# A change to a kernel

A Trainium2 kernel in Tile. Each change is traced through the code before it is run; then its result is given, and at the end why.

## The inputs

From the reference program:

~~~python
D_MODEL = 1024
BATCH = 1
SEQ = 1024
DEPTH = 2
N_MIXERS = 2
N_MLA_LAYERS = (DEPTH + 1) // 2
N_DIL_LAYERS = DEPTH // 2
MLA_HEADS = 16
MLA_NOPE = 64
MLA_ROPE = 32
MLA_QK = MLA_NOPE + MLA_ROPE
MLA_V = 64
Q_LORA = 3 * D_MODEL // 8
KV_LORA = D_MODEL // 4
MLA_IN = Q_LORA + KV_LORA + MLA_ROPE
ROPE_THETA = 10000.0
Q_BLOCK = 128
DIL_GROUPS = ((128, 1), (512, 4), (2048, 16))
N_DIL_GROUPS = len(DIL_GROUPS)
DIL_HEADS = 16
DIL_HEAD_DIM = 64
DIL_IN = N_DIL_GROUPS * 3 * DIL_HEADS * DIL_HEAD_DIM
N_BUCKETS = 32
MAX_DISTANCE = 1024
D_FF = 4 * D_MODEL
N_MOD = 6
EPS = 1e-6
kernel_name = "hybrid_mla_dilated_encoder"
_drawn_inputs = setup_inputs
def setup_inputs(seed: int = 0) -> dict:
    key = jax.random.key(seed)
    ks = jax.random.split(key, 24)
    f32 = jnp.float32
    nrm = lambda k, shape, s: jax.random.normal(k, shape, f32) * s
    gain = lambda k, shape: 1.0 + 0.05 * jax.random.normal(k, shape, f32)
    D = D_MODEL
    return {
        "x": nrm(ks[0], (BATCH, SEQ, D), 1.0),
        "c": nrm(ks[1], (BATCH, D), 1.0),
        "positions": jnp.broadcast_to(jnp.arange(SEQ, dtype=jnp.int32), (BATCH, SEQ)),
        "ada_w": nrm(ks[2], (DEPTH, D, N_MOD * D), 0.5 * D ** -0.5),
        "ada_b": nrm(ks[3], (DEPTH, N_MOD * D), 0.02),
        "norm_mix": gain(ks[4], (DEPTH, D)),
        "norm_mlp": gain(ks[5], (DEPTH, D)),
        "mlp_w1": nrm(ks[6], (DEPTH, D, D_FF), D ** -0.5),
        "mlp_w2": nrm(ks[7], (DEPTH, D_FF, D), D_FF ** -0.5),
        "mla_w_in": nrm(ks[8], (N_MLA_LAYERS, D, MLA_IN), D ** -0.5),
        "mla_g_qa": gain(ks[9], (N_MLA_LAYERS, Q_LORA)),
        "mla_w_qb": nrm(ks[10], (N_MLA_LAYERS, Q_LORA, MLA_HEADS * MLA_QK), Q_LORA ** -0.5),
        "mla_g_kva": gain(ks[11], (N_MLA_LAYERS, KV_LORA)),
        "mla_w_kvb": nrm(ks[12], (N_MLA_LAYERS, KV_LORA, MLA_HEADS * (MLA_NOPE + MLA_V)), KV_LORA ** -0.5),
        "mla_g_q": gain(ks[13], (N_MLA_LAYERS, MLA_QK)),
        "mla_g_k": gain(ks[14], (N_MLA_LAYERS, MLA_QK)),
        "mla_w_o": nrm(ks[15], (N_MLA_LAYERS, MLA_HEADS * MLA_V, D), (MLA_HEADS * MLA_V) ** -0.5),
        "dil_w_in": nrm(ks[16], (N_DIL_LAYERS, D, DIL_IN), D ** -0.5),
        "dil_g_q": gain(ks[17], (N_DIL_LAYERS, N_DIL_GROUPS, DIL_HEAD_DIM)),
        "dil_g_k": gain(ks[18], (N_DIL_LAYERS, N_DIL_GROUPS, DIL_HEAD_DIM)),
        "dil_w_o": nrm(ks[19], (N_DIL_LAYERS, DIL_HEADS * DIL_HEAD_DIM, D), (DIL_HEADS * DIL_HEAD_DIM) ** -0.5),
        "rel_bias": nrm(ks[20], (N_BUCKETS, N_DIL_GROUPS * DIL_HEADS), 0.3),
    }
def setup_inputs(seed=0):
    import zlib
    import numpy as np
    out = dict(_drawn_inputs(seed))
    spreads = {}
    factors = {'norm_mix': 8.0,
     'mla_g_qa': 8.0,
     'mla_w_qb': 2.748,
     'mla_g_kva': 8.0,
     'mla_g_q': 8.0,
     'mla_g_k': 8.0,
     'dil_g_q': 8.0,
     'dil_g_k': 8.0,
     'rel_bias': 5.849}
    for name, (base, spread) in spreads.items():
        noise = np.random.default_rng([zlib.crc32(name.encode()), seed]).standard_normal(out[name].shape)
        drawn = base * np.exp(spread * noise) if base else spread * noise
        out[name] = jnp.asarray(drawn.astype(out[name].dtype))
    for name, factor in factors.items():
        out[name] = (out[name] * factor).astype(out[name].dtype)
    return out
~~~

## The kernel

This version passes the check below. Parts that the changes do not touch are left out, as marked.

~~~python
import math
from contextlib import ExitStack
from fractions import Fraction
import concourse.bass as bass
import concourse.tile as tile
from concourse import mybir
from concourse.masks import make_identity
F32 = mybir.dt.float32
F32R = mybir.dt.float32r
F16 = mybir.dt.float16
BF16 = mybir.dt.bfloat16
I32 = mybir.dt.int32
# ... lines 13 to 15 left out
PSUM = bass.MemoryType.PSUM
DRAM = bass.MemoryType.DRAM
P = 128
D = 1024
S = 1024
NT = 8
ND = 8
EPS = 1e-6
H = 16
# ... lines 25 to 32 left out
TURN = "0.15915494309189533576888376337251436203445964574045644874766734405889679763422653509011380276625308595607"
# ... lines 34 to 55 stand in the diff
        self.n += 1
        return f"{s}_{self.n}"
    def G(self, name, shape=(P, 1024), dt=F32R):
        return self.gp.tile(list(shape), dt, tag="g", name=self.nm(name))
    def T(self, name, shape=(P, 512), dt=F32, tag="t2"):
        return self.tp.tile(list(shape), dt, tag=tag, name=self.nm(name))
    def sm(self, name, n, dt=F32, bufs=6):
        return self.sp.tile([P, n], dt, tag=f"s{n}", bufs=bufs, name=self.nm(name))
    def C(self, name, shape, dt=F32):
        return self.cp.tile(list(shape), dt, tag=name, name=name)
    def M(self, name, shape, dt=F32):
        return self.mp.tile(list(shape), dt, tag=name, name=name)
    def setup(self):
        nc, a = self.nc, self.a
        nc.scalar.preload_act_table_set("natural_log_exp_and_others")
        self.ident = self.C("ident", [P, P])
# ... lines 72 to 77 stand in the diff
        nc = self.nc
# ... lines 79 to 82 left out
        nc.scalar.activation(l, ms, AF.Ln, bias=self.eps)
# ... lines 84 to 89 left out
    def split(self, hi, lo, src, lo_eng=None):
        nc = self.nc
        nc.scalar.activation(hi, src, AF.Copy)
        (lo_eng or nc.vector).tensor_tensor(lo, src, hi.bitcast(F32), op=ALU.subtract)
    def consts(self, psp):
# ... lines 95 to 102 left out
        ps = psp.tile([P, 512], F32, tag="b1", name=self.nm("psc"))
        nc.tensor.transpose(ps[:, 0:128], rows, self.ident)
        nc.tensor.transpose(ps[:, 128:133], rows2[0:5, :], self.ident[0:5, 0:5])
        self.colc = self.C("colc", [P, 136])
# ... lines 107 to 111 left out
        nc.vector.tensor_scalar(e, e, 1.0, None, op0=ALU.add)
# ... lines 113 to 155 stand in the diff
        ms = self.sm("xms", 4)
        for i in range(4):
            junk = self.G("xj", dt=F32)
            nc.scalar.activation(junk, xs[half * 4 + i], AF.Square, scale=1.0 / 32.0, accum_out=ms[:, i : i + 1])
        r = self.rstd(ms, 4, "xr")
        out = []
        for i in range(4):
            g = self.G("xh", dt=F32)
# ... lines 164 to 182 stand in the diff
        mm(out, lh, rl, start=False, stop=False)
        mm(out, ll, rh, start=False, stop=last)
    def load(self, src, shape, name, dt=F32, alloc=None):
        g = (alloc or self.G)(name, shape, dt)
        self.nc.sync.dma_start(out=g, in_=src)
        return g
    def wsplit(self, src, shape, name, row=None, gain=None, alloc=None):
        nc = self.nc
        raw = self.load(src, shape, name + "r")
        hi, lo = ((alloc or self.G)(name + k, shape) for k in "hl")
        if row is not None:
            nc.gpsimd.tensor_tensor(raw, raw, row, op=ALU.mult)
        if gain is not None:
            nc.scalar.activation(hi, raw, AF.Copy, scale=gain)
            nc.vector.scalar_tensor_tensor(lo, raw, gain, hi.bitcast(F32), op0=ALU.mult, op1=ALU.subtract)
        else:
            self.split(hi, lo, raw)
        return hi, lo
# ... lines 201 to 203 left out
        pos = self.M("posc", [P, 8], I32)
# ... lines 205 to 214 left out
        ang, a1, a2, acc, pr, t, it = mk("ang"), mk("a1", F32R), mk("a2"), mk("acc"), mk("pr"), mk("itf"), mk("it", I32)
        tt(v3(ang), posf.unsqueeze(2).broadcast_to([P, 8, 16]), inv.unsqueeze(1).broadcast_to([P, 8, 16]), op=ALU.mult)
# ... lines 217 to 255 left out
    def rope(self, eng, out, x, t, n, name):
# ... lines 257 to 264 left out
        u = self.mp.tile([P, n, 16], F32, tag="rp", bufs=3, name=self.nm(name + "u2"))
        w = self.mp.tile([P, n, 16], F32, tag="rp", bufs=3, name=self.nm(name + "w2"))
# ... lines 267 to 286 stand in the diff
                    nc.scalar.activation(junk[:, 0:384], ps[:, 0, 0:384], AF.Square, scale=QL ** -0.5,
# ... lines 288 to 296 left out
                for c in range(5):
                    pt = psp.tile([P, 512], F32, tag="b1", name=self.nm("pslt"))
                    for i in range(4):
                        nc.tensor.transpose(pt[:, i * P : (i + 1) * P], lats[i][:, c * P : (c + 1) * P], self.ident)
                    sl = slice(half * 512, half * 512 + 512)
                    self.split(latT[0][c][:, sl], latT[1][c][:, sl], pt)
# ... lines 303 to 309 stand in the diff
        gk = self.M("gk", [P, QK])
        nc.sync.dma_start(out=gq, in_=a["mla_g_q"].broadcast_to([P, QK]))
# ... lines 312 to 319 left out
        with tc.tile_pool(name="psB", bufs=2, space=PSUM, reuse_waits="tile") as psp:
# ... lines 321 to 371 left out
        OT, OTs, heads = [], [], {}
        with tc.tile_pool(name="psC", bufs=2, space=PSUM, reuse_waits="tile") as psp:
# ... lines 374 to 410 left out
                    u["ps"] = psp.tile([P, 1024], F32, tag="s", name=self.nm("pss"))
# ... lines 412 to 417 left out
                    nc.vector.tensor_reduce(m, u["ps"], op=ALU.min, axis=AX.X)
# ... lines 419 to 437 left out
                    avs[h] = psp.tile([P, 2, 256], F32, tag="av", bufs=1, name=self.nm("pav"))
# ... lines 439 to 461 left out
            for n in range(N + 13):
# ... lines 463 to 468 left out
                    transp(us[(n - 5) // 4], (n - 5) % 4)
# ... lines 470 to 476 stand in the diff
        for t in range(NT):
            x = (self.G if xg else self.X)("x", dt=F32)
            for p0, n, src in xsrc(t):
                nc.sync.dma_start(out=x[p0 : p0 + n, :], in_=src)
# ... lines 481 to 486 stand in the diff
                    ks = slice(b * 512, (b + 1) * 512)
                    for d in range(ND):
                        self.mm3(ps[:, ks], OTs[d][0][:, ts], OTs[d][1][:, ts], wo[d][0][:, ks], wo[d][1][:, ks],
                                 d == 0, d == ND - 1)
                y = self.G("y", dt=F32)
# ... lines 492 to 498 stand in the diff
            def up(c):
                w1 = [self.wsplit(a["mlp_w1"][l, g * 512 : (g + 1) * 512, c * 256 : (c + 1) * 256]
                                  .rearrange("(d p) f -> p d f", p=P), (P, 4, 256), "w1") for g in range(2)]
                us = [[self.X(f"u{k}") for k in range(2)] for _ in range(2)]
                for half in range(2):
                    for f in range(2):
                        ps = psp.tile([P, 512], F32, tag="u", bufs=3, name=self.nm("psu"))
                        fs = slice(f * P, (f + 1) * P)
# ... lines 507 to 513 stand in the diff
                        nc.vector.tensor_tensor(r, r, r, op=ALU.mult)
                        hs = slice(half * 512, (half + 1) * 512)
                        self.split(us[f][0][:, hs], us[f][1][:, hs], r)
                return us
            def down(c, us):
                w2 = [self.wsplit(a["mlp_w2"][l, (2 * c + f) * P : (2 * c + f + 1) * P, :], (P, 1024), "w2", row=gate)
                      for f in range(2)]
                for t in range(NT):
                    ts = slice(t * P, (t + 1) * P)
                    ps = psp.tile([P, 1024], F32, tag="y", name=self.nm("psy"))
                    for b in range(2):
                        ks = slice(b * 512, (b + 1) * 512)
                        for f in range(2):
                            self.mm3(ps[:, ks], us[f][0][:, ts], us[f][1][:, ts], w2[f][0][:, ks], w2[f][1][:, ks],
                                     f == 0, f == 1)
# ... lines 529 to 576 stand in the diff
            else:
                segs = [(1, 64, 0, 63), (65, 63, 1, 0)]
                nc.vector.memset(dl, 0)
# ... lines 580 to 612 stand in the diff
                    PAD = 256
                    pk = g1.tile([P, PAD + S + 512], I32, name=f"pk{g}", tag="pk")
# ... lines 615 to 626 left out
                    for t in range(NT):
# ... lines 628 to 630 left out
                        elif g == 1:
                            tok = lambda j: t // 2 + 4 * ((t % 2) * P - 64 + j)
                            q0 = t // 2 + 4 * (t % 2) * P
                            pq = pos[:, q0 : q0 + 4 * 127 + 1 : 4].unsqueeze(1)
                        else:
# ... lines 636 to 642 stand in the diff
                                nc.vector.tensor_tensor(
                                    dl.rearrange("p k (r l) -> p k r l", r=2),
                                    key.unsqueeze(2).unsqueeze(3).broadcast_to([P, 8, 2, 64]),
                                    pq.broadcast_to([P, 8, 2, 64]), op=ALU.subtract)
# ... lines 647 to 656 stand in the diff
                                    nc.tensor.matmul(ps[:, kb].rearrange("p h q -> p (h q)"), X[:, kb, :], Dm[k],
                                                     start=k == 0, stop=k == 2)
                            bt = gp.tile([P, H, 8, 4], F32, name=self.nm("gb"), tag="gb")
# ... lines 660 to 666 stand in the diff
            return [(0, P, dram[t * P : (t + 1) * P, :])]
        if g == 1:
# ... lines 669 to 680 stand in the diff
        mkp = lambda name, bufs: ctx.enter_context(tc.tile_pool(name=name, bufs=bufs, reuse_waits="tile"))
        dpool = mkp("dil", 2)
        psp = ctx.enter_context(tc.tile_pool(name="psD", bufs=8, space=PSUM, reuse_waits="tile"))
        D_ = lambda name, shape, dt, bufs: dpool.tile(list(shape), dt, tag=name, bufs=bufs, name=self.nm(name))
        PS = lambda name, dt=F32: psp.tile([P, 512], dt, tag="b", name=self.nm(name))
# ... lines 686 to 698 left out
        def weights(c0s, name):
            out = []
            for half in range(2):
                raw = self.G(name + "r", (P, 4, 256), F32)
                o = 0
                for c0, n in c0s:
                    nc.sync.dma_start(out=raw[:, :, o : o + n],
                                      in_=w_in[half * 512 : (half + 1) * 512, c0 : c0 + n].rearrange("(d p) f -> p d f", p=P))
                    o += n
                hi, lo = self.G(name + "h", (P, 4, 256)), self.G(name + "l", (P, 4, 256))
                self.split(hi, lo, raw)
                out.append((hi, lo))
# ... lines 711 to 723 stand in the diff
            r4 = r.rearrange("p (i e) -> p i e", e=64)
            nc.scalar.activation(v4[:, :, 0:64], p4, AF.Copy)
# ... lines 726 to 728 left out
            if g == 2:
                for i in range(2):
# ... lines 731 to 740 stand in the diff
                nc.sync.dma_start(out=VS[t][64:128], in_=vst[0:64, i])
# ... lines 742 to 752 stand in the diff
            nc.scalar.activation(sq, ps, AF.Square, scale=0.125)
            nc.vector.tensor_reduce(ms, sq.rearrange("p (n e) -> p n e", e=64), op=ALU.add, axis=AX.X)
# ... lines 755 to 790 left out
        def scores(u, t):
# ... lines 792 to 798 stand in the diff
            w0 = min(max(P * t - 64, 0), S - 256)
# ... lines 800 to 805 left out
            lo, hi = span(g, t)
# ... lines 807 to 822 left out
        def ptrans(u, t, p):
            blocks = [(64, 0)] if u["g"] == 2 else [(0, 0), (128, 1)]
            ps = PS("pspt")
            n = len(blocks)
            for e in range(2):
                for c, b in blocks:
                    nc.tensor.transpose(ps[:, (n * e + b) * P : (n * e + b + 1) * P], p[:, e, c : c + P], self.ident)
            pT = D_("pT", (P, 2, 4 * P), F16, 2)
            nc.scalar.activation(pT[:, 0, 0 : 2 * n * P], ps[:, 0 : 2 * n * P], AF.Copy)
            nc.vector.tensor_tensor(pT[:, 1, 0 : 2 * n * P], ps[:, 0 : 2 * n * P], pT[:, 0, 0 : 2 * n * P], op=ALU.subtract)
            return pT
# ... lines 834 to 844 left out
            nc.vector.tensor_reduce(u["U"][:, t, :].rearrange("p (e d) -> p e d", e=2),
                                    ps[:, 0:384].rearrange("p (e k d) -> p e d k", e=2, k=3), op=ALU.add, axis=AX.X)
            if t == 7:
                finish(u)
        OTs = []
        merged = {}
        def finish(u):
# ... lines 852 to 908 left out
            hi, lo = self.G("oTh"), self.G("oTl")
# ... lines 910 to 915 left out
            if pr < 6:
                for k, x in enumerate((hi, lo)):
                    nc.sync.dma_start(out=oTd[pr, k], in_=x.bitcast(F32))
                OTs.append(None)
            else:
# ... lines 921 to 971 stand in the diff
# ... lines 972 to 974 left out
def program(tc, a):
    nc = tc.nc
# ... lines 977 to 1023 stand in the diff
# ... lines 1024 to 1027 left out
def shape_constants():
# ... lines 1029 to 1031 left out
    for i in range(32):
        if i < 16:
            lo, hi = -(th[i + 1] - 1), -th[i]
# ... lines 1035 to 1059 left out
~~~

## The check

Each version is built for the chip and then run in the instruction-level simulator with its race detector on. The run must end, and the outputs must be finite and agree with the reference within bounds. A version can fail by a data race, a semaphore race, a deadlock, NaN or inf, wrong values, a read of memory that it has not written, or a refusal by the build. The simulator fills memory that was never written with NaN and refuses most reads of bytes that still belong to an earlier tile. Tile gives a tile its slot at its first write; tiles of one tag take their slots in the order in which the code first writes them, while other ready work may be reordered; a deadlock over slots is found when the kernel is built.

## Change 1, to the kernel above

~~~diff
--- before.py
+++ after.py
@@ -34,22 +34,22 @@
 SIN = [6.283185307179272, -41.34170223990397, 81.60524914911338, -76.70584755192637, 42.058135154406145,
        -15.081487582176214, 3.6658800799569424]
 class K:
-    def __init__(self, ctx, tc, a, ng=31):
+    def __init__(self, ctx, tc, a, ng=30):
         self.ctx, self.tc, self.nc, self.a = ctx, tc, tc.nc, a
         nc = tc.nc
         self.cp = ctx.enter_context(tc.tile_pool(name="const", bufs=1))
         self.gp = ctx.enter_context(tc.tile_pool(name="gran", bufs=ng))
-        self.tp = ctx.enter_context(tc.tile_pool(name="tmp", bufs=3))
+        self.tp = ctx.enter_context(tc.tile_pool(name="tmp", bufs=4))
         self.sp = ctx.enter_context(tc.tile_pool(name="small", bufs=4))
         self.dp = ctx.enter_context(tc.tile_pool(name="scratch", bufs=1, space=DRAM))
         self.n = 0
         self.ax = None
-    def aux(self, n=16):
-        self.ax = self.tc.tile_pool(name=self.nm("aux"), bufs=n, reuse_waits="tile")
-        self.ap = self.ax.__enter__()
+    def aux(self, n=15):
+        self.ax = ExitStack()
+        self.ap = self.ax.enter_context(self.tc.tile_pool(name=self.nm("aux"), bufs=n, reuse_waits="tile"))
+        self.dap = self.ax.enter_context(self.tc.tile_pool(name=self.nm("ada"), bufs=3, reuse_waits="tile"))
     def aux_end(self):
-        self.ax.__exit__(None, None, None)
-        self.ax = None
+        self.ax.close()
     def X(self, name, shape=(P, 1024), dt=F32R):
         return self.ap.tile(list(shape), dt, tag="x", name=self.nm(name))
     def nm(self, s):
@@ -72,6 +72,8 @@
         make_identity(nc, self.ident)
         self.ones = self.C("ones", [P, P])
         nc.vector.memset(self.ones, 1.0)
+        self.mods = {}
+        self.gates = self.dp.tile([4, 1024], F32, name="gates")
         self.eps = self.C("eps", [P, 1])
         nc.vector.memset(self.eps, EPS)
     def rstd(self, ms, n, name):
@@ -113,43 +115,40 @@
         nc.vector.reciprocal(e, e)
         self.cond = self.C("cond", [P, 8])
         nc.vector.tensor_tensor(self.cond, cc, e, op=ALU.mult)
-    def ada_acc(self, l, s):
+    def ada_half(self, l, s, half, psp, tag):
         nc = self.nc
         w = self.a["ada_w"][l].rearrange("(p j) n -> p j n", j=8)
-        acc = self.G("adacc", dt=F32)
+        acc = self.dap.tile([P, 512], F32, tag="acc", bufs=2, name=self.nm("adacc"))
+        c0 = s * 1024 + half * 512
         for j in range(8):
-            g = self.G("adaw", dt=F32)
-            nc.sync.dma_start(out=g, in_=w[:, j, s * 1024 : (s + 1) * 1024])
+            g = self.dap.tile([P, 512], F32, tag="w", bufs=3, name=self.nm("adaw"))
+            nc.sync.dma_start(out=g, in_=w[:, j, c0 : c0 + 512])
             if j == 0:
                 nc.vector.tensor_scalar(acc, g, self.cond[:, 0:1], None, op0=ALU.mult)
             else:
                 nc.vector.scalar_tensor_tensor(acc, g, self.cond[:, j : j + 1], acc, op0=ALU.mult, op1=ALU.add)
-        return acc
-    def ada_col(self, l, s, psp):
-        nc = self.nc
-        acc = self.ada_acc(l, s)
-        ps = psp.tile([P, 512], F32, tag="b1", name=self.nm("psac"))
-        for d in range(ND):
+        ps = psp.tile([P, 512], F32, tag=tag, bufs=1 if tag == "m" else None, name=self.nm("psac"))
+        if s % 3 == 2:
+            row = self.T("grow")[0:1, :]
+            nc.sync.dma_start(out=row, in_=self.a["ada_b"][l : l + 1, c0 : c0 + 512])
+            nc.tensor.matmul(ps[0:1, :], self.ones[:, 0:1], acc, start=True, stop=True)
+            nc.vector.tensor_tensor(row, ps[0:1, :], row, op=ALU.add)
+            nc.sync.dma_start(out=self.gates[l * 2 + s // 3 : l * 2 + s // 3 + 1, half * 512 : half * 512 + 512], in_=row)
+            return
+        m = self.mods.setdefault((l, s), None)
+        if m is None:
+            m = self.mods[(l, s)] = self.C(f"mod{l}{s}", [P, 8])
+        for d in range(4):
             nc.tensor.matmul(ps[:, d : d + 1], acc[:, d * P : (d + 1) * P], self.ones[:, 0:1], start=True, stop=True)
-        m = self.C(f"mod{l}{s}", [P, 8])
-        nc.vector.tensor_tensor(m, ps[:, 0:8], self.colc[:, l * 48 + s * 8 : l * 48 + s * 8 + 8], op=ALU.add)
-        return m
-    def ada_mod(self, l, s, psp, gcol):
-        nc = self.nc
-        sc = self.ada_col(l, s + 1, psp)
-        sh = self.ada_col(l, s, psp)
-        nc.vector.scalar_tensor_tensor(sc, sc, 1.0, self.colc[:, gcol : gcol + 8], op0=ALU.add, op1=ALU.mult)
-        return sc, sh
-    def ada_gate(self, l, s, psp, tag="b1"):
-        nc = self.nc
-        acc = self.ada_acc(l, s)
-        br = self.G("gbrow", dt=F32)
-        nc.sync.dma_start(out=br, in_=self.a["ada_b"][l : l + 1, s * 1024 : (s + 1) * 1024].broadcast_to([P, 1024]))
-        g = self.G("gate", dt=F32)
-        for h in range(2):
-            ps = psp.tile([P, 512], F32, tag=tag, name=self.nm("psag"))
-            nc.tensor.matmul(ps, self.ones, acc[:, h * 512 : (h + 1) * 512], start=True, stop=True)
-            nc.vector.tensor_tensor(g[:, h * 512 : (h + 1) * 512], ps, br[:, h * 512 : (h + 1) * 512], op=ALU.add)
+        o = slice(half * 4, half * 4 + 4)
+        c = l * 48 + s * 8 + half * 4
+        nc.vector.tensor_tensor(m[:, o], ps[:, 0:4], self.colc[:, c : c + 4], op=ALU.add)
+        if s % 3 == 1:
+            c = (96 if s == 1 else 112) + l * 8 + half * 4
+            nc.vector.scalar_tensor_tensor(m[:, o], m[:, o], 1.0, self.colc[:, c : c + 4], op0=ALU.add, op1=ALU.mult)
+    def gate(self, l, k, alloc=None):
+        g = (alloc or self.G)("gate", dt=F32)
+        self.nc.sync.dma_start(out=g, in_=self.gates[l * 2 + k : l * 2 + k + 1, :].broadcast_to([P, 1024]))
         return g
     def xhat(self, xs, half, spill=None):
         nc = self.nc
@@ -164,19 +163,33 @@
             nc.vector.tensor_scalar(g, xs[half * 4 + i], r[:, i : i + 1], None, op0=ALU.mult)
             out.append(g)
         return out
-    def hT_half(self, xh, am, sh, psp, tag="b1"):
+    def hT_half(self, xh, mods, psp, tag, H=None, half=0, stage=None):
         nc = self.nc
-        Hh = [[self.G(f"hT{k}", [P, 2, 512]) for _ in range(4)] for k in range(2)]
+        sh, am = mods
+        if H is None:
+            Hh = [[self.G(f"hT{k}", [P, 2, 512]) for _ in range(4)] for k in range(2)]
+            at = lambda k, d: Hh[k][d // 2][:, d % 2, :]
+        else:
+            at = lambda k, d: H[k][d][:, half * 512 : (half + 1) * 512]
+        xT = []
         for d in range(ND):
             ps = psp.tile([P, 512], F32, tag=tag, name=self.nm("pst"))
             for i in range(4):
                 nc.tensor.transpose(ps[:, i * P : (i + 1) * P], xh[i][:, d * P : (d + 1) * P], self.ident)
-            t = self.T("ht")
-            nc.vector.tensor_scalar(t, ps, am[:, d : d + 1], sh[:, d : d + 1], op0=ALU.mult, op1=ALU.add)
-            self.split(Hh[0][d // 2][:, d % 2, :], Hh[1][d // 2][:, d % 2, :], t)
-        return Hh
-    def hs(self, Hh, k, d, t):
-        return Hh[t // 4][k][d // 2][:, d % 2, (t % 4) * P : (t % 4 + 1) * P]
+            if stage is not None:
+                if d % 2 == 0:
+                    xT.append(stage("xT", (P, 2, 512), F32))
+                nc.scalar.activation(xT[-1][:, d % 2, :], ps, AF.Copy)
+            else:
+                xT.append(ps)
+                self.modulate(at(0, d), at(1, d), ps, am, sh, d)
+        if stage is not None:
+            return at, xT
+        return at
+    def modulate(self, hi, lo, x, am, sh, d):
+        t = self.T("ht")
+        self.nc.vector.tensor_scalar(t, x, am[:, d : d + 1], sh[:, d : d + 1], op0=ALU.mult, op1=ALU.add)
+        self.split(hi, lo, t)
     def mm3(self, out, lh, ll, rh, rl, first, last):
         mm = self.nc.tensor.matmul
         mm(out, lh, rh, start=first, stop=False)
@@ -267,20 +280,23 @@
         eng.tensor_tensor(u, x2, cos, op=ALU.mult)
         eng.tensor_tensor(w, x1, sin, op=ALU.mult)
         eng.tensor_tensor(out[:, :, 16:32], u, w, op=ALU.add)
-    def mla(self, Hh):
+    def mla(self, wi, Hs, filler):
         nc, a, tc = self.nc, self.a, self.tc
-        wi = [self.wsplit(a["mla_w_in"][0, d * P : (d + 1) * P, :], (P, 672), "wi", alloc=self.X if d < 7 else None) for d in range(ND)]
         latT = [[self.X(f"latT{k}") for _ in range(5)] for k in range(2)]
         krw = self.M("krw", [P, 8, 32])
         kr = self.M("kr", [P, 8, 32])
         with tc.tile_pool(name="psA", bufs=2, space=PSUM, reuse_waits="tile") as psp:
             for half in range(2):
                 lats = []
+                h = Hs[half]()
                 for t in range(half * 4, half * 4 + 4):
+                    for f in filler.pop(0) if filler else ():
+                        f(psp, "b1")
+                    tl = slice((t % 4) * P, (t % 4 + 1) * P)
                     ps = psp.tile([P, 2, 512], F32, tag="b2", name=self.nm("psin"))
                     for o, n, b in ((0, 384, 0), (384, 288, 1)):
                         for d in range(ND):
-                            self.mm3(ps[:, b, 0:n], self.hs(Hh, 0, d, t), self.hs(Hh, 1, d, t),
+                            self.mm3(ps[:, b, 0:n], h(0, d)[:, tl], h(1, d)[:, tl],
                                      wi[d][0][:, o : o + n], wi[d][1][:, o : o + n], d == 0, d == ND - 1)
                     ms = self.sm("lms", 2)
                     junk = self.G("lj", dt=F32)
@@ -303,7 +319,7 @@
         for t in range(NT):
             self.rope(nc.vector, kr[:, t : t + 1, :], krw[:, t : t + 1, :], t, 1, "kr")
         krss = self.M("krss", [P, 8])
-        krsq = self.M("krsq", [P, 8, 32])
+        krsq = self.T("krsq", [P, 8, 32])
         nc.vector.tensor_tensor(krsq, krw, krw, op=ALU.mult)
         nc.vector.tensor_reduce(krss, krsq, op=ALU.add, axis=AX.X)
         gq = self.M("gq", [P, QK])
@@ -470,7 +486,7 @@
                 if 0 <= n - 9 < N:
                     av(us[(n - 9) // 4], (n - 9) % 4)
         return OTs
-    def proj_res(self, OTs, w_o, gate, xsrc, xg=False):
+    def proj_res(self, OTs, w_o, gate, xsrc, filler, xg=False):
         nc = self.nc
         wo = [self.wsplit(w_o[d * P : (d + 1) * P, :], (P, 1024), "wo", alloc=self.X if xg else None) for d in range(ND)]
         xs = []
@@ -481,6 +497,8 @@
             xs.append(x)
         with self.tc.tile_pool(name="psO", bufs=3, space=PSUM, reuse_waits="tile") as psp:
             for t in range(NT):
+                for f in filler.pop(0) if filler else ():
+                    f(psp, "m")
                 ts = slice(t * P, (t + 1) * P)
                 ps = psp.tile([P, 1024], F32, tag="y", name=self.nm("psy"))
                 for b in range(2):
@@ -492,7 +510,7 @@
                 nc.vector.tensor_tensor(y, ps, gate, op=ALU.mult)
                 nc.vector.tensor_tensor(xs[t], xs[t], y, op=ALU.add)
         return xs
-    def mlp(self, l, Hh, gate, xs):
+    def mlp(self, l, h, gate, xs, filler):
         nc, a = self.nc, self.a
         NC = FF // 256
         with self.tc.tile_pool(name="psM", bufs=2, space=PSUM, reuse_waits="tile") as psp:
@@ -507,7 +525,7 @@
                         for d in range(ND):
                             w = w1[d // 4]
                             self.mm3(ps, w[0][:, d % 4, fs], w[1][:, d % 4, fs],
-                                     Hh[half][0][d // 2][:, d % 2, :], Hh[half][1][d // 2][:, d % 2, :],
+                                     h[half](0, d), h[half](1, d),
                                      d == 0, d == ND - 1)
                         r = self.T("relu")
                         nc.scalar.activation(r, ps, AF.Relu)
@@ -529,48 +547,54 @@
                     nc.vector.tensor_tensor(xs[t], xs[t], ps, op=ALU.add)
             us = up(0)
             for c in range(NC):
+                for f in filler.pop(0) if filler else ():
+                    f(psp, "m")
                 nxt = up(c + 1) if c + 1 < NC else None
                 down(c, us)
                 us = nxt
-    def bias_tables(self, psp):
-        nc, a, tc = self.nc, self.a, self.tc
-        HS = P * 384
-        self.bias = [[self.dp.tile([9, H, HS], F32, name=f"bias{g}")] for g in range(3)]
-        bp = self.ctx2.enter_context(tc.tile_pool(name="bias", bufs=1, reuse_waits="tile"))
-        bnd = self.C("bnd", [P, 2])
-        nc.sync.dma_start(out=bnd, in_=a["bounds"][:, 0:2])
-        pos = self.G("posrow", (P, S), I32)
-        nc.sync.dma_start(out=pos, in_=a["positions"].broadcast_to([P, S]))
-        d1 = self.G("d1", (1, S), I32)
-        d2 = self.G("d2", (1, S), I32)
+    def bias_check(self):
+        nc, a = self.nc, self.a
+        self.HS = P * 384
+        self.bias = [self.dp.tile([9, H, self.HS], F32, name=f"bias{g}") for g in range(3)]
+        pos, d1, d2 = (self.G(n, (1, S), I32) for n in ("cpos", "d1", "d2"))
         df = self.G("df", (1, S), F32)
-        mx = bp.tile([1, 1], F32, name="dmx")
-        fl = bp.tile([1, 1], I32, name="dfl")
+        mx, fl = self.C("dmx", [1, 1]), self.C("dfl", [1, 1], I32)
         n = S - 1
-        nc.vector.tensor_tensor(d1[:, 0:n], pos[0:1, 1:S], pos[0:1, 0:n], op=ALU.subtract)
+        nc.sync.dma_start(out=pos, in_=a["positions"])
+        nc.vector.tensor_tensor(d1[:, 0:n], pos[:, 1:S], pos[:, 0:n], op=ALU.subtract)
         nc.vector.tensor_tensor(d2[:, 0:n], d1[:, 0:n], d1[:, 0:1].broadcast_to([1, n]), op=ALU.subtract)
         nc.vector.tensor_copy(df[:, 0:n], d2[:, 0:n])
         nc.vector.tensor_reduce(mx, df[:, 0:n], op=ALU.max, axis=AX.X, apply_absolute_value=True)
         nc.vector.tensor_scalar(fl, mx, 0.0, None, op0=ALU.is_equal)
         self.even = nc.values_load(fl[0:1, 0:1], min_val=0, max_val=1,
                                    skip_runtime_bounds_check_because="a comparison gives 0 or 1")
-        tab = bp.tile([P, 48], F32, name="tab")
+    def bias_setup(self, bp, pos):
+        nc, a = self.nc, self.a
+        nc.sync.dma_start(out=pos, in_=a["positions"].broadcast_to([P, S]))
+        bnd = bp.tile([P, 2], F32, tag="bnd", name=self.nm("bnd"))
+        nc.sync.dma_start(out=bnd, in_=a["bounds"][:, 0:2])
+        tab = bp.tile([P, 48], F32, tag="tab", name=self.nm("tab"))
         for k in range(4):
             nc.sync.dma_start(out=tab[32 * k : 32 * k + 32, :], in_=a["rel_bias"])
         parts = []
         for k in range(3):
-            tb = bp.tile([P, 48], BF16, name=f"tab{k}")
+            tb = bp.tile([P, 48], BF16, tag=f"tab{k}", name=self.nm("tabp"))
             nc.vector.tensor_copy(tb, tab)
             if k < 2:
                 nc.vector.tensor_tensor(tab, tab, tb, op=ALU.subtract)
             parts.append(tb)
-        def onehot(out, delta, dfl, t):
-            nc.vector.tensor_copy(dfl, delta)
-            q = dfl.partition_size()
-            nc.vector.tensor_scalar(t, dfl, bnd[0:q, 0:1], None, op0=ALU.is_ge)
-            nc.vector.scalar_tensor_tensor(out, dfl, bnd[0:q, 1:2], t, op0=ALU.is_le, op1=ALU.mult)
+        return pos, bnd, parts
+    def onehot(self, bnd, out, delta, dfl, t):
+        nc = self.nc
+        nc.vector.tensor_copy(dfl, delta)
+        q = dfl.partition_size()
+        nc.vector.tensor_scalar(t, dfl, bnd[0:q, 0:1], None, op0=ALU.is_ge)
+        nc.vector.scalar_tensor_tensor(out, dfl, bnd[0:q, 1:2], t, op0=ALU.is_le, op1=ALU.mult)
+    def bias_even(self, bp, psp, tag):
+        nc = self.nc
+        pos, bnd, parts = self.bias_setup(bp, self.G("posrow", (P, S), I32))
         for g, dil in enumerate((1, 4, 16)):
-            dl = bp.tile([32, 129], I32, name=f"dl{g}")
+            dl = bp.tile([32, 129], I32, tag="dl", name=self.nm("dl"))
             p32 = pos[0:32, :]
             if g < 2:
                 segs = [(0, 129, 0, 64)]
@@ -580,33 +604,37 @@
             for m, cnt, k0, q0 in segs:
                 nc.vector.tensor_tensor(dl[:, m : m + cnt], p32[:, k0 * dil : (k0 + cnt - 1) * dil + 1 : dil],
                                         p32[:, q0 * dil : q0 * dil + 1].broadcast_to([32, cnt]), op=ALU.subtract)
-            X = bp.tile([32, 129], BF16, name=f"oh{g}")
-            dfl = bp.tile([32, 129], F32, name=f"dlf{g}")
-            t = bp.tile([32, 129], F32, name=f"dlt{g}")
-            onehot(X, dl, dfl, t)
-            ps = psp.tile([P, 512], F32, tag="b1", name=self.nm("psb"))
+            X = bp.tile([32, 129], BF16, tag="oh", name=self.nm("oh"))
+            dfl = bp.tile([32, 129], F32, tag="dlf", name=self.nm("dlf"))
+            t = bp.tile([32, 129], F32, tag="dlt", name=self.nm("dlt"))
+            self.onehot(bnd, X, dl, dfl, t)
+            ps = psp.tile([P, 512], F32, tag=tag, bufs=1 if tag == "m" else None, name=self.nm("psb"))
             for k in range(3):
                 nc.tensor.matmul(ps[0:H, 0:129], parts[k][0:32, g * H : (g + 1) * H], X, start=k == 0, stop=k == 2)
-            V = bp.tile([H, 384], F32, name=f"bv{g}")
+            V = bp.tile([H, 384], F32, tag="bv", name=self.nm("bv"))
             nc.vector.memset(V, NEG)
             lo, hi = (0, 129) if g < 2 else (1, 128)
             nc.vector.tensor_copy(V[:, lo:hi], ps[0:H, lo:hi])
             src = V.unsqueeze(1).broadcast_to([H, P, 384])
             if g < 2:
-                nc.sync.dma_start(out=self.bias[g][0][8].rearrange("h (q c) -> h q c", c=384), in_=src)
+                nc.sync.dma_start(out=self.bias[g][8].rearrange("h (q c) -> h q c", c=384), in_=src)
             else:
-                f2 = self.dp.tile([H, HS], F32, name="f2")
+                f2 = self.dp.tile([H, self.HS], F32, name="f2")
                 nc.sync.dma_start(out=f2.rearrange("h (q c) -> h q c", c=384), in_=src)
                 v383 = lambda x: x[:, 0 : P * 383].rearrange("h (q c) -> h q c", c=383)
                 for half in range(2):
                     q = slice(64 * half, 64 * half + 64)
                     own, other = 64 + 64 * half, 128 - 64 * half
                     neg = 200 + 60 * half
-                    dst, f = v383(self.bias[g][0][8]), v383(f2)
+                    dst, f = v383(self.bias[g][8]), v383(f2)
                     nc.sync.dma_start(out=dst[:, q, own : own + 64], in_=f[:, q, own : own + 64])
                     nc.sync.dma_start(out=dst[:, q, other : other + 64], in_=f[:, q, neg : neg + 64])
+    def bias_any(self):
+        nc, a, tc = self.nc, self.a, self.tc
         with tc.If(self.even == 0):
-            with tc.tile_pool(name="gen", bufs=2) as gp, tc.tile_pool(name="gen1", bufs=1) as g1:
+            with tc.tile_pool(name="gen", bufs=2) as gp, tc.tile_pool(name="gen1", bufs=1) as g1, \
+                    tc.tile_pool(name="genp", bufs=3, space=PSUM) as psp:
+                pos, bnd, parts = self.bias_setup(g1, g1.tile([P, S], I32, name="gpos"))
                 msk = g1.tile([P, 2, 256], F32, name="msk")
                 nc.sync.dma_start(out=msk, in_=a["bounds"][:, 2:514].rearrange("p (a b) -> p a b", a=2))
                 for g, dil in enumerate((1, 4, 16)):
@@ -636,7 +664,7 @@
                             tok = lambda j: 2 * t + (j - 64) // 64 + 16 * ((j - 64) % 64)
                             pq = pos.rearrange("p (l r) -> p r l", r=16)[:, 2 * t : 2 * t + 2, :].unsqueeze(1)
                         for j0 in range(64, 192, 32) if g == 2 else range(0, 256, 32):
-                            dl = self.G("gd", (P, 8, P), I32)
+                            dl = gp.tile([P, 8, P], I32, name=self.nm("gd"), tag="gd")
                             k0 = PAD + tok(j0)
                             key = pk[:, k0 : k0 + 28 * dil + 1 : 4 * dil]
                             if g == 2:
@@ -647,10 +675,10 @@
                             else:
                                 nc.vector.tensor_tensor(dl, key.unsqueeze(2).broadcast_to([P, 8, P]),
                                                         pq.broadcast_to([P, 8, P]), op=ALU.subtract)
-                            fd = self.G("gf", (P, 8, P), F32)
-                            ft = self.G("gt", (P, 8, P), F32)
+                            fd = gp.tile([P, 8, P], F32, name=self.nm("gf"), tag="gf")
+                            ft = gp.tile([P, 8, P], F32, name=self.nm("gt"), tag="gt")
                             X = gp.tile([P, 8, P], BF16, name=self.nm("gx"), tag="gx")
-                            onehot(X, dl, fd, ft)
+                            self.onehot(bnd, X, dl, fd, ft)
                             ps = psp.tile([P, 8, H, 4], F32, tag="b1", name=self.nm("psg"))
                             for kb in range(8):
                                 for k in range(3):
@@ -660,7 +688,7 @@
                             mk = msk[:, 1 if g == 2 else 0, j0 : j0 + 32].rearrange("p (k q) -> p k q", q=4)
                             nc.vector.tensor_tensor(bt, ps.rearrange("p k h q -> p h k q"),
                                                     mk.unsqueeze(1).broadcast_to([P, H, 8, 4]), op=ALU.add)
-                            dst = self.bias[g][0][t][:, 0 : P * 383].rearrange("h (q c) -> q h c", c=383)
+                            dst = self.bias[g][t][:, 0 : P * 383].rearrange("h (q c) -> q h c", c=383)
                             nc.sync.dma_start(out=dst[:, :, j0 : j0 + 32], in_=bt.rearrange("p h k q -> p h (k q)"))
     def perm(self, dram, g, t):
         if g == 0:
@@ -669,12 +697,7 @@
             return [(0, P, dram.rearrange("(l r) d -> r l d", r=4)[t // 2, (t % 2) * P : (t % 2 + 1) * P, :])]
         v = dram.rearrange("(l r) d -> r l d", r=16)
         return [(64 * i, 64, v[2 * t + i]) for i in range(2)]
-    def load_perm(self, dram, g, t, name, alloc=None):
-        x = (alloc or self.G)(name, (P, 1024), F32)
-        for p0, n, src in self.perm(dram, g, t):
-            self.nc.sync.dma_start(out=x[p0 : p0 + n, :], in_=src)
-        return x
-    def dil(self, xhd, am, sh):
+    def dil(self, hT):
         nc, a, tc = self.nc, self.a, self.tc
         w_in = a["dil_w_in"][0]
         ctx = ExitStack()
@@ -711,13 +734,10 @@
             return out
         def project(Hh, w, ps, i, t):
             for d in range(ND):
-                self.mm3(ps[:, i * 256 : (i + 1) * 256], self.hs(Hh, 0, d, t), self.hs(Hh, 1, d, t),
+                self.mm3(ps[:, i * 256 : (i + 1) * 256], Hh[0][d][:, t * P : (t + 1) * P], Hh[1][d][:, t * P : (t + 1) * P],
                          w[d // 4][0][:, d % 4, :], w[d // 4][1][:, d % 4, :], d == 0, d == ND - 1)
-        def vstep(Hh, w, VS, g, tp):
-            ps = PS("psv")
-            for i in range(2):
-                project(Hh, w, ps, i, 2 * tp + i)
-            vst = D_("vst", (P, 2, 4, 192), BF16, 1) if g < 2 else D_("vs", (P, 2, 4, 192), BF16, 7)
+        def vstep(ps, VS, g, tp):
+            vst = D_("vst", (P, 2, 4, 192), BF16, 1) if g < 2 else D_("vs", (P, 2, 4, 192), BF16, 8)
             p4 = ps.rearrange("p (i h e) -> p (i h) e", i=2, e=64)
             v4 = vst.rearrange("p i h e -> p (i h) e")
             r = self.T("vr")
@@ -731,10 +751,10 @@
                     VS[2 * tp + i] = vst[:, i]
                 return
             if tp == 0:
-                vs = D_("vs", (P, 2, 4, 192), BF16, 7)
+                vs = D_("vs", (P, 2, 4, 192), BF16, 8)
                 VS[0], VS[1] = vs[:, 0], vs[:, 1]
                 nc.gpsimd.memset(VS[0][0:64], 0)
-            vs = D_("vs", (P, 2, 4, 192), BF16, 7)
+            vs = D_("vs", (P, 2, 4, 192), BF16, 8)
             VS[2 * tp + 2], VS[2 * tp + 3] = vs[:, 0], vs[:, 1]
             for i in range(2):
                 t = 2 * tp + i
@@ -742,11 +762,8 @@
                 nc.sync.dma_start(out=VS[t + 1][0:64], in_=vst[64:128, i])
             if tp == 3:
                 nc.gpsimd.memset(VS[8][64:128], 0)
-        def qkstep(u, tp):
+        def qkstep(u, tp, ps):
             g = u["g"]
-            ps = PS("psqk")
-            for i in range(2):
-                project(u["H"], u["w"], ps, i, 2 * tp + i)
             p8 = ps.rearrange("p (n e) -> p n e", e=64)
             sq = self.T("dsq")
             ms = self.sm("dms", 8)
@@ -792,7 +809,7 @@
             g, pr = u["g"], u["pr"]
             bt = D_("bt", (P, 2, 256), F32, 2)
             idx = self.even * (8 - t) + t
-            src = self.bias[g][0][bass.ds(idx, 1), 2 * pr : 2 * pr + 2, 0 : P * 383]
+            src = self.bias[g][bass.ds(idx, 1), 2 * pr : 2 * pr + 2, 0 : P * 383]
             b0, b1 = (64, 192) if g == 2 else (0, 256)
             nc.sync.dma_start(out=bt[:, :, b0:b1], in_=src.rearrange("o h (q c) -> q (o h) c", c=383)[:, :, b0:b1])
             ps = PS("pss")
@@ -921,51 +938,83 @@
                 OTs.append((hi, lo))
         def cols(g, kind, h, n):
             return (g * 3 + kind) * 1024 + h * 64
-        V = {}
-        pend = {}
-        def at(k, f):
-            pend.setdefault(k, []).append(f)
-        def run_pending(n):
-            for f in pend.pop(n, []):
-                f()
-        def att(tiles, n):
-            for u, t in tiles:
-                p = scores(u, t)
-                def tr(u=u, t=t, p=p):
-                    pT = ptrans(u, t, p)
-                    at(n + 2, lambda: av(u, t, pT))
-                at(n + 1, tr)
-        def chain(u, tp, n):
-            s4 = qkstep(u, tp)
-            at(n + 1, lambda: stacks(u, tp, s4))
-            tiles = [(u, 2 * tp - 1), (u, 2 * tp)] if tp else [(u, 0)]
-            at(n + 2, lambda: att(tiles, n + 2))
-            if tp == 3:
-                at(n + 3, lambda: att([(u, 7)], n + 3))
-        n = 0
+        steps = []
         for g in range(3):
-            Hh = []
-            for half in range(2):
-                xh = [self.load_perm(xhd, g, 4 * half + i, "xhp") for i in range(4)]
-                Hh.append(self.hT_half(xh, am, sh, psp, tag="b"))
             for pr in range(8):
-                qd = pr // 2
                 if pr % 2 == 0:
-                    V[(g, qd)] = {}
-                    vw = weights([(cols(g, 2, 4 * qd, 256), 256)], "wv")
-                u = {"g": g, "pr": pr, "H": Hh, "q": {}, "V": V[(g, qd)]}
-                u["w"] = weights([(cols(g, 0, 2 * pr, 128), 128), (cols(g, 1, 2 * pr, 128), 128)], "wqk")
-                u["k"] = D_("kT", (P, 2, S), F32R, 2)
-                u["U"] = self.G("U", (P, 8, P), F32)
-                for tp in range(4):
-                    if pr % 2 == 0:
-                        vstep(Hh, vw, V[(g, qd)], g, tp)
-                    chain(u, tp, n)
-                    n += 1
-                    run_pending(n)
-        while pend:
-            n += 1
-            run_pending(n)
+                    steps += [("v", g, pr, tp) for tp in range(4)]
+                steps += [("qk", g, pr, tp) for tp in range(4)]
+        steps += [None] * 3
+        units, VSs, wts = {}, {}, {}
+        scored, ready, stacking = [], [], None
+        def fetch(n):
+            if n < len(steps) and steps[n] is not None and steps[n][3] == 0:
+                kind, g, pr, _ = steps[n]
+                if kind == "v":
+                    wts[n] = weights([(cols(g, 2, 2 * pr, 256), 256)], "wv")
+                else:
+                    wts[n] = weights([(cols(g, 0, 2 * pr, 128), 128), (cols(g, 1, 2 * pr, 128), 128)], "wqk")
+        fetch(0)
+        group = 0
+        for n, step in enumerate(steps):
+            fetch(n + 4)
+            ps = None
+            if step is not None:
+                kind, g, pr, tp = step
+                if g != group:
+                    form = "p (l r) -> p r l" if g == 1 else "p (b l a) -> p a b l"
+                    k0 = dict(r=4) if g == 1 else dict(a=4, b=4)
+                    new = [[None] * ND for _ in range(2)]
+                    for d in range(ND):
+                        for k in range(2):
+                            x = new[k][d] = self.G("hTp")
+                            src = hT[k][d].bitcast(F32).rearrange(form, **k0)
+                            dst = x.rearrange("p (r l) -> p r l", r=4) if g == 1 else x.rearrange("p (a b l) -> p a b l", a=4, b=4)
+                            e = (2 * d + k) % 3
+                            for q in range(1 if g == 1 else 4):
+                                o, i = (dst, src) if g == 1 else (dst[:, q], src[:, q])
+                                if e == 0:
+                                    nc.scalar.activation(o, i, AF.Copy)
+                                elif e == 1:
+                                    nc.vector.tensor_copy(o, i)
+                                else:
+                                    nc.gpsimd.tensor_scalar(o, i, 1.0, 1.0, op0=ALU.mult, op1=ALU.mult)
+                    hT, group = new, g
+                if tp == 0:
+                    w = wts.pop(n)
+                    if kind == "v":
+                        VSs[(g, pr // 2)] = {}
+                    else:
+                        u = {"g": g, "pr": pr, "q": {}, "V": VSs[(g, pr // 2)], "k": D_("kT", (P, 2, S), F32R, 2),
+                             "U": self.G("U", (P, 8, P), F32)}
+            pT = [(u_, t_, ptrans(u_, t_, p_)) for u_, t_, p_ in scored]
+            if step is not None:
+                ps = PS("psproj")
+                project(hT, w, ps, 0, 2 * tp)
+            for x in pT:
+                av(*x)
+            scored = [(u_, t_, scores(u_, t_)) for u_, t_ in ready]
+            if step is not None:
+                project(hT, w, ps, 1, 2 * tp + 1)
+            if stacking is not None:
+                stacks(*stacking)
+                u_, tp_ = stacking[:2]
+                ready = carry + ([(u_, 2 * tp_ - 1), (u_, 2 * tp_)] if tp_ else [(u_, 0)])
+                carry = [(u_, 7)] if tp_ == 3 else []
+            else:
+                ready, carry = (carry if n else []), []
+            stacking = None
+            if step is not None:
+                if kind == "v":
+                    vstep(ps, VSs[(g, pr // 2)], g, tp)
+                else:
+                    stacking = (u, tp, qkstep(u, tp, ps))
+        for _ in range(3):
+            pT = [(u_, t_, ptrans(u_, t_, p_)) for u_, t_, p_ in scored]
+            for x in pT:
+                av(*x)
+            scored = [(u_, t_, scores(u_, t_)) for u_, t_ in ready]
+            ready, carry = carry, []
         ctx.close()
         for pr in range(6):
             OTs[pr] = tuple(self.G("oT") for k in range(2))
@@ -977,47 +1026,57 @@
     with ExitStack() as ctx:
         k = K(ctx, tc, a)
         k.setup()
+        xrow = lambda t: a["x"][0, t * P : (t + 1) * P, :]
+        xs = [k.load(xrow(t), (P, 1024), "x") for t in range(4)]
+        k.bias_check()
+        k.bias_any()
+        k.aux()
+        mctx = ExitStack()
+        k.mp = mctx.enter_context(tc.tile_pool(name="mla", bufs=1))
         with tc.tile_pool(name="ps0", bufs=3, space=PSUM, reuse_waits="tile") as psp:
-            with ExitStack() as k.ctx2:
-                k.consts(psp)
-                k.bias_tables(psp)
-            k.aux()
-            am, sh = k.ada_mod(0, 0, psp, 96)
-            xs = [k.load(a["x"][0, t * P : (t + 1) * P, :], (P, 1024), "x") for t in range(NT)]
-            Hh = [k.hT_half(k.xhat(xs, h), am, sh, psp) for h in range(2)]
-            mctx = ExitStack()
-            k.mp = mctx.enter_context(tc.tile_pool(name="mla", bufs=1))
+            k.consts(psp)
+            at, xT = k.hT_half(k.xhat(xs, 0), (None, None), psp, "b1", stage=k.G)
+            wi = [k.wsplit(a["mla_w_in"][0, d * P : (d + 1) * P, :], (P, 672), "wi", alloc=k.X if d < 7 else None)
+                  for d in range(ND)]
+            for s in (1, 0):
+                for half in range(2):
+                    k.ada_half(0, s, half, psp, "b1")
+            xs += [k.load(xrow(t), (P, 1024), "x") for t in range(4, 8)]
+            mods = k.mods[(0, 0)], k.mods[(0, 1)]
+            for d in range(ND):
+                k.modulate(at(0, d), at(1, d), xT[d // 2][:, d % 2, :], mods[1], mods[0], d)
             k.rope_tables()
-            gate = k.ada_gate(0, 2, psp)
-        OTs = k.mla(Hh)
+            at1 = k.hT_half(k.xhat(xs, 1), mods, psp, "b1")
+        ada = lambda l, s, half: (lambda psp, tag: k.ada_half(l, s, half, psp, tag))
+        fill = [[] for _ in range(4)] + [[ada(0, 2, 0)], [ada(0, 2, 1)]]
+        OTs = k.mla(wi, [lambda: at, lambda: at1], fill)
         mctx.close()
-        xs = k.proj_res(OTs, a["mla_w_o"][0], gate, lambda t: [(0, P, a["x"][0, t * P : (t + 1) * P, :])])
-        with tc.tile_pool(name="ps1", bufs=2, space=PSUM, reuse_waits="tile") as psp:
-            am, sh = k.ada_mod(0, 3, psp, 112)
-            gate = k.ada_gate(0, 5, psp)
-            Hh = [k.hT_half(k.xhat(xs, h), am, sh, psp) for h in range(2)]
-        k.mlp(0, Hh, gate, xs)
+        fill = [[ada(0, s, h)] for s in (4, 3, 5) for h in range(2)]
+        xs = k.proj_res(OTs, a["mla_w_o"][0], k.gate(0, 0), lambda t: [(0, P, xrow(t))], fill)
+        h = []
+        with tc.tile_pool(name="ps1", bufs=4, space=PSUM, reuse_waits="tile") as psp:
+            for half in range(2):
+                h.append(k.hT_half(k.xhat(xs, half), (k.mods[(0, 3)], k.mods[(0, 4)]), psp, "b1"))
+        with tc.tile_pool(name="bias", bufs=1) as bp:
+            fill = [[] for _ in range(2)] + [[lambda psp, tag: k.bias_even(bp, psp, tag)]]
+            fill += [[ada(1, s, half)] for s in (1, 0, 2, 4, 3, 5) for half in range(2)]
+            k.mlp(0, h, k.gate(0, 1), xs, fill)
         xd = k.dp.tile([S, D], F32, name="xd")
-        xhd = k.dp.tile([S, D], F32, name="xhd")
-        with tc.tile_pool(name="ps2", bufs=2, space=PSUM, reuse_waits="tile") as psp:
-            am, sh = k.ada_mod(1, 0, psp, 104)
-        for half in range(2):
-            xh = k.xhat(xs, half)
-            for i in range(4):
-                t = 4 * half + i
-                nc.sync.dma_start(out=xd[t * P : (t + 1) * P, :], in_=xs[t])
-                nc.sync.dma_start(out=xhd[t * P : (t + 1) * P, :], in_=xh[i])
+        H = [[k.G("hT") for _ in range(ND)] for _ in range(2)]
+        with tc.tile_pool(name="ps2", bufs=4, space=PSUM, reuse_waits="tile") as psp:
+            for half in range(2):
+                k.hT_half(k.xhat(xs, half), (k.mods[(1, 0)], k.mods[(1, 1)]), psp, "b1", H=H, half=half)
+        for t in range(NT):
+            nc.sync.dma_start(out=xd[t * P : (t + 1) * P, :], in_=xs[t])
         k.aux_end()
-        OTs = k.dil(xhd, am, sh)
+        OTs = k.dil(H)
         k.aux()
-        with tc.tile_pool(name="ps3", bufs=2, space=PSUM, reuse_waits="tile") as psp:
-            gate = k.ada_gate(1, 2, psp)
-        xs = k.proj_res(OTs, a["dil_w_o"][0], gate, lambda t: k.perm(xd, 2, t), xg=True)
-        with tc.tile_pool(name="ps4", bufs=2, space=PSUM, reuse_waits="tile") as psp:
-            am, sh = k.ada_mod(1, 3, psp, 120)
-            gate = k.ada_gate(1, 5, psp)
-            Hh = [k.hT_half(k.xhat(xs, h), am, sh, psp) for h in range(2)]
-        k.mlp(1, Hh, gate, xs)
+        xs = k.proj_res(OTs, a["dil_w_o"][0], k.gate(1, 0), lambda t: k.perm(xd, 2, t), [], xg=True)
+        h = []
+        with tc.tile_pool(name="ps4", bufs=4, space=PSUM, reuse_waits="tile") as psp:
+            for half in range(2):
+                h.append(k.hT_half(k.xhat(xs, half), (k.mods[(1, 3)], k.mods[(1, 4)]), psp, "b1"))
+        k.mlp(1, h, k.gate(1, 1), xs, [])
         for t in range(NT):
             for p0, n, dst in k.perm(a["out"], 2, t):
                 nc.sync.dma_start(out=dst, in_=xs[t][p0 : p0 + n, :])
~~~

### Trace

1. Hunks, in order.
 - `ng` 31→30, `tmp` bufs 3→4; `aux` default 16→15, plus an "ada" pool (tags `acc`, `w`).
 - `setup`: dict `mods`, DRAM tile `gates`.
 - `ada_half`/`gate` replace `ada_acc`/`ada_col`/`ada_mod`/`ada_gate`; they use PSUM tag "b1" or "m".
 - `hT_half` returns an accessor and can stage; `modulate` is new.
 - `mla`: `wi` comes from outside, fillers are added, `krsq` moves to `T`.
 - `proj_res` and `mlp`: fillers on tag "m".
 - Bias: split into check, setup, even and any; `self.bias[g]` loses one index.
 - `dil`: takes `hT`, permutes on chip, `vs` bufs 7→8, new step pipeline.
 - `program`: reordered; the second `k.aux()` is kept.

2. Modulation columns. `c = (96 if s == 1 else 112) + l * 8 + half * 4` gives 96, 104, 112, 120 for (l,s) = (0,1), (1,1), (0,4), (1,4). The old calls passed the same four bases. Each half writes `m[:, o]` over 0:4 then 4:8, so 8 columns are filled. Gate rows `l*2 + s//3` are 0..3, and `gate(l, k)` reads those same rows. The indices agree.

3. Are the fillers all run before their readers? `mla` pops 6 of 8 trips, which covers (0,2) in both halves before `k.gate(0, 0)`. `proj_res` pops 6 of 8, covering s = 4, 3, 5. `mlp` has NC = 16 trips and 3 + 12 = 15 entries, the last being (1,5) half 1. Every `mods` and `gates` entry is therefore produced first.

4. PSUM banks (8 of 2 KiB per partition, as the Trainium skill states). `psO`: "y" 2 banks × 3 = 6, "m" 1, total 7. `psM`: "u" 3, "y" 2×2 = 4, "m" 1, total 8. `psA`: "b1" 2, "b2" 4, total 6. `genp`: 8·16·4 fp32 = 2 KiB, 3 slots. All fit.

5. SBUF growth. The tag pools go from 31·4 + 16·4 + 3·2 = 194 KiB to 30·4 + 15·4 + 4·2 + (2+3)·2 = 198 KiB. `krsq` leaves `mla` with 1 KiB. The `mla` and const totals include left-out lines, so the sum cannot be formed.

6. Slots of tag "x" in `mla`: `wi` for d<7 takes 7×2 = 14, and `latT` adds 10. With 15 slots, one `latT` fits before `wi` is released. Can `wi` still be released? Its last reader is t = 7's projection. That needs "b2" banks, `lj` and `lats`, but no `latT`. The half-0 `pslt` tiles stall on "b1", and the fillers at t = 4, 5 queue behind them, but no projection reads a filler's result. "g" holds at most 16 hT + 2 `wi` + 8 `lats` + a junk tile of these, 27 of 30. Half 1 can run ahead and `wi` then frees. This stall is not a cycle. Slot use in lines 321 to 461 is left out.

7. Tag "x" in the first `mlp`: `xs` holds 8 (`self.X`, as `xg` is False), `us` 4 and `nxt` 4, making 16 against 15. The missing slot is `nxt`'s f=1 lo tile. It waits on `us` of trip c, which `down(c, us)` releases. `down` reads `us`, `w2` and "y", never `nxt`. Held meanwhile: two `r` tiles of 4 in "t2", and on "g" 16 hT + gate 1 + 6 `w1` + 6 `w2` = 29 of 30. `down(c)` can proceed, so overlap is lost but progress is not.

8. Tag "x" in the second `proj_res`. The call is `xs = k.proj_res(OTs, a["dil_w_o"][0], ..., [], xg=True)`, after `k.aux()` with its new default `n=15`. In it, `wo = [self.wsplit(..., alloc=self.X if xg else None) for d in range(ND)]`. In `wsplit`, `hi, lo = ((alloc or self.G)(name + k, shape) for k in "hl")` takes two "x" tiles per d; only `raw` goes to "g" through `load`. First writes run in order:
 - d=0: slots 0, 1;
 - d=3: slots 6, 7;
 - d=6: slots 12, 13;
 - d=7: hi in slot 14, lo is the 16th tile.
 The pool has 15 slots (0..14). The old default of 16 held exactly these tiles.

9. Can any `wo` tile be released before `wo[7]` lo is written? Each is read for every t in `for t in range(NT)`, by `self.mm3(ps[:, ks], OTs[d][0][:, ts], OTs[d][1][:, ts], wo[d][0][:, ks], wo[d][1][:, ks], d == 0, d == ND - 1)`, so its last reader is t = 7, b = 1. At t = 0, b = 0, the d = 7 `mm3` reads `wo[7][1]`, so tile 0's "y" accumulation cannot finish. "y" has 3 slots, so even with reordering t = 1 and t = 2 stop at d = 7 likewise, and t = 3 gets no bank pair until tile 0 is evacuated by `nc.vector.tensor_tensor(y, ps, gate, op=ALU.mult)`. Trip t = 7 never runs, no `wo` slot frees, and `wo[7]` lo never gets one. That is a closed cycle.

10. Does anything break it? `xs` uses `self.G` here, the filler list is empty, and `aux_end` closed the earlier aux pool, so the 15 slots start free. No reordering makes the 16 live tiles fit, because all 16 are needed by one accumulation while each still has a later reader that gets no "y" slot. In the first `proj_res`, `wo` sits on "g", so this cycle belongs to the dilated layer alone.

11. Remaining places. `bias_any` runs before `consts`; it uses `bounds`, `positions` and `rel_bias` through its own `bias_setup`, and `self.even` and `self.bias` are set in `bias_check`. The chunk `dst` now indexes `self.bias[g][t]`, matching the list without the inner `[...]`. In `dil`, `carry` is bound at n = 0 by the else branch. The permuted `hT` copies place 16 new "g" tiles while 16 old are live, 32 against 30. Each copy reads only its own old tile, and releases follow once the previous group's projections end, so old slots free one by one.

12. Weighing: the modulation, gate and PSUM changes hold, and the tight "x" counts in `mla` and the first `mlp` only delay work. The second `proj_res` needs 16 simultaneously live tiles in 15 slots on every schedule. The forecast is a slot deadlock on `wo[7]` lo, found when the kernel is built.

Verdict before the run: it deadlocks (chance of passing: 4 in 100).

### Result

The version deadlocked.

~~~text
DeadlockException: Deadlock detected!
Tile wol_7189_38904 (needed by I-38906, InstTensorTensor from kernel.py::95) is waiting for a slot of tag 'x' of pool 'aux_7163' (bufs=15); all of that tag's slots are held by woh_7167_38861, woh_7170_38867, woh_7173_38873, woh_7176_38879, woh_7179_38885, woh_7182_38891, woh_7185_38897, woh_7188_38903, wol_7168_38862, wol_7171_38868, wol_7174_38874, wol_7177_38880, wol_7180_38886, wol_7183_38892, wol_7186_38898.
Tile psy_7204_39090 (needed by I-39091, InstMatmult from kernel.py::195) is waiting for a slot of tag 'y' of pool 'psO' (bufs=3); all of that tag's slots are held by psy_7198_38934, psy_7200_38986, psy_7202_39038.
If the tiles on a line above must be live at the same time, raise bufs= for their tag or give some of them another tag.
  line 1115, in kernel: with tile.TileContext(nc) as tc:
~~~

## Trying a fix

Steps 8 and 9 found this: `wol_7189_38904` is `wo[7]` lo, the 15 holders of tag 'x' are the other `wo` halves, and `psy_7204_39090` is the fourth tile of 'y'. One pair must leave 'x'; "g" has room without enlarging a pool.

~~~diff
--- before.py
+++ after.py
@@ -489,5 +489,5 @@
     def proj_res(self, OTs, w_o, gate, xsrc, filler, xg=False):
         nc = self.nc
-        wo = [self.wsplit(w_o[d * P : (d + 1) * P, :], (P, 1024), "wo", alloc=self.X if xg else None) for d in range(ND)]
+        wo = [self.wsplit(w_o[d * P : (d + 1) * P, :], (P, 1024), "wo", alloc=self.X if xg and d < 7 else None) for d in range(ND)]
         xs = []
         for t in range(NT):
~~~

Tag 'x' then holds 14 tiles in 15 slots. On "g" the second `proj_res` holds 16 `OTs`, the gate, 2 `wo` and 8 `xs`, 27 of 30, which leaves `y` room. The second `mlp` holds 25 and needs 5 more while weights split, exactly 30, with `raw` freed in turn. SBUF does not grow. The remaining risk is a hidden fault in values or the tight "g" count, so a pass is likely. Chance of passing: 83 in 100.

The patched version passed the check.

The run confirms that no slot deadlock is left and that outputs agree; the patched version was not run on a chip. The patch removes the deadlock and writes no explicit dependency into the kernel. It keeps the change whole, but takes two more "g" slots in the second `proj_res`. "One pair must leave 'x'" is too strong: moving one tile, or a 16th slot, would break the cycle if space allows. No single hunk was tested alone.

## Why change 1 failed

The deciding rule, which the message's own advice supports, is that tiles which must be live together need at least that many slots of their tag. Other ready work may be reordered, but no order lowers the number that one accumulation needs while later trips that get no slot for their own accumulation still read all of them.

Before the change, `def aux(self, n=16)` gave the second `proj_res` one "x" slot for each `wo` half, with none to spare.

On a chip. The build stops while the instructions are being ordered, so no program exists and nothing reaches a chip.

The trace in hindsight. Steps 8 to 10 decided it, and they hold. Step 5's sums hold too: 31·4 + 16·4 + 3·2 = 194 KiB before, and 120 + 60 + 8 + 10 = 198 KiB after. Step 6's progress in `mla` rested partly on left-out lines. The patched version keeps `n=15` and passed, so the waits of steps 6 and 7 close no cycle, nor does step 11's 32 against 30 in tag "g".

To carry over. When a change lowers the number of slots of a tag, recount at every place that opens or uses the pool the tiles of that tag that must be live at the same time, such as those that one accumulation needs and later trips that get no slot for their own accumulation still read.
